# A change to a kernel

A Trainium2 kernel in Tile. Each change is traced through the code before it is run; then its result is given, and at the end why.

## The inputs

From the reference program:

~~~python
D_MODEL = 1024
BATCH = 1
SEQ = 256
DEPTH = 2
CHUNK = 64
MEM_LEN = 256
RET_HEADS = 4
RET_HD = 128
RET_W = RET_HEADS * RET_HD
ROPE_BASE = 10000.0
RWKV_HEADS = 8
RWKV_HD = 64
RWKV_W = RWKV_HEADS * RWKV_HD
W_LORA = 64
A_LORA = 64
G_LORA = 128
RWKV_GN_EPS = 64e-5
XA_HEADS = 4
XA_HD = D_MODEL // XA_HEADS
N_EXPERTS = 16
N_GROUPS = 4
EXPERTS_PER_GROUP = N_EXPERTS // N_GROUPS
TOP_K = 2
D_EXPERT = 512
ALPHA = (2 * DEPTH) ** 0.25
BETA = (8 * DEPTH) ** -0.25
LN_EPS = 1e-5
RET_COLS = 4 * RET_W
RWKV_COLS = 3 * RWKV_W + W_LORA + A_LORA + G_LORA
GATE_COLS = 2 * D_MODEL
N_IN = RET_COLS + RWKV_COLS + GATE_COLS
kernel_name = 'hybrid_retention_rwkv7_memxattn_groupmoe_deepnorm'
~~~

The reference program's inputs, by name, type and shape:

~~~text
x: float32 [1, 256, 1024]
mem: float32 [1, 256, 1024]
ln_in_g: float32 [1024]
ln_in_b: float32 [1024]
router_w: float32 [1024, 16]
router_bias: float32 [16]
w_in: float32 [2, 1024, 5888]
ret_gn_g: float32 [2, 512]
rwkv_mu: float32 [2, 1792]
rwkv_w_up: float32 [2, 64, 512]
rwkv_w0: float32 [2, 512]
rwkv_a_up: float32 [2, 64, 512]
rwkv_a0: float32 [2, 512]
rwkv_g_up: float32 [2, 128, 512]
rwkv_k_k: float32 [2, 512]
rwkv_k_a: float32 [2, 512]
rwkv_r_k: float32 [2, 8, 64]
rwkv_ln_g: float32 [2, 512]
rwkv_ln_b: float32 [2, 512]
w_ret_up: float32 [2, 512, 1024]
w_rwkv_up: float32 [2, 512, 1024]
w_out: float32 [2, 1024, 1024]
ln1_g: float32 [2, 1024]
ln1_b: float32 [2, 1024]
xa_wq: float32 [2, 1024, 1024]
xa_wkv: float32 [2, 1024, 2048]
xa_wo: float32 [2, 1024, 1024]
ln2_g: float32 [2, 1024]
ln2_b: float32 [2, 1024]
moe_w_gate: float32 [2, 16, 1024, 512]
moe_w_up: float32 [2, 16, 1024, 512]
moe_w_down: float32 [2, 16, 512, 1024]
ln3_g: float32 [2, 1024]
ln3_b: float32 [2, 1024]
~~~

## The kernel

This version passes the check below. Parts that the changes do not touch are left out, as marked.

~~~python
import math
from contextlib import ExitStack
from itertools import chain
import numpy as np
import concourse.bass as bass
import concourse.tile as tile
from concourse import mybir
F32 = mybir.dt.float32
F32R = mybir.dt.float32r
BF16 = mybir.dt.bfloat16
I32 = mybir.dt.int32
AF = mybir.ActivationFunctionType
OP = mybir.AluOpType
AX = mybir.AxisListType
PSUM = bass.MemoryType.PSUM
L = 2
S = 256
D = 1024
DK = D // 128
CH = 64
NE = 16
NP = NE // 2
FE = 512
CAP = 64
RET_W = 512
RW_W = 512
RET_COLS = 4 * RET_W
RW_COLS = 3 * RW_W + 256
GATE0 = RET_COLS + RW_COLS
NMORE = 5
NEXTRA = 4
NQ = 0
NM = 1
W2 = 8
NXE = 6
PREP = 6
REST = 3
PREPF = 3
OUTF = 0
FILL = ((3,) * 2 + (2,) * 6 + (2,) * 4 + (0,) * 14,
        (1,) * 2 + (3,) * 6 + (1,) * 4 + (0,) * 14)
ALPHA = float((2 * L) ** 0.25)
LN_EPS = 1e-5
GN_EPS = 64e-5
WSCALE = math.exp(-0.5)
V_MU, V_W0, V_A0, V_KK, V_KA, V_RK, V_LG, V_LB, V_GN = 0, 14, 18, 22, 26, 30, 34, 38, 42
NVEC = 46
# ... lines 48 to 74 left out
    same = ss // CH == tt // CH
    before = ss // CH < tt // CH
# ... lines 77 to 82 left out
    def pack(names):
        off, at = {}, 0
        for k in names:
            off[k] = (at, at + c[k].shape[1])
            at += c[k].shape[1]
        return np.ascontiguousarray(np.concatenate([np.asarray(c[k], np.float32) for k in names], 1)), off
# ... lines 89 to 91 left out
def flat(ap):
    n = len(ap.shape) - 1
    names = " ".join("abcdefg"[:n])
    return ap.rearrange(f"p {names} -> p ({names})") if n > 1 else ap
def DQ(nc):
    return nc.sync
class Build:
    def __init__(self, tc, a, taps=None, layers=L, stop=None):
        self.tc, self.nc, self.a, self.taps, self.layers, self.stop = tc, tc.nc, a, taps or {}, layers, stop
        self.ahead = []
    def tap(self, name, ap):
        if name in self.taps:
            self.nc.sync.dma_start(out=self.taps[name], in_=ap)
    def mm(self, out, lhsT, rhs, start, stop):
        self.nc.tensor.matmul(out, lhsT, rhs, start=start, stop=stop, skip_group_check=True)
    def tr(self, out, in_):
        k = in_.shape[0]
        self.nc.tensor.transpose(out, in_, self.c["ident"][:k, :k])
    def split(self, src, hi, lo, eng=None):
        self.nc.scalar.copy(out=hi, in_=src)
        (eng or self.nc.vector).tensor_sub(out=lo, in0=src, in1=hi)
    def behind(self, ins):
        return self.tc.issue_after(ins.ins)
    def slot(self, shape):
        pool, name, bufs = self.ring[0]
        self.ring = self.ring[1:] + self.ring[:1]
        return pool.tile(shape, F32, name=name, tag=name, bufs=bufs)
    def fetch(self, src, shape):
        raw = self.slot(shape)
        self.nc.sync.dma_start(out=raw, in_=src)
        return raw
    def prefetch(self, pieces):
        for src, shape in pieces:
            self.ahead.append((src, self.fetch(src, shape)))
    def take(self, src, shape):
        if self.ahead:
            want, raw = self.ahead.pop(0)
            assert str(want) == str(src)
        else:
            raw = self.fetch(src, shape)
        return raw
    def weights(self, src, shape):
        raw = self.take(src, shape)
        n = shape[1] // 2
        for j in range(2):
            w = self.wpool.tile([128, 2, n, shape[2]], F32R, name="wh", tag="wh", bufs=self.nhi)
            hi, lo = w[:, 0], w[:, 1]
            self.split(flat(raw[:, j * n:j * n + n, :]), flat(hi), flat(lo))
            yield hi, lo
    def cols(self, w, c0, n=256):
        return self.weights(*self.piece(w, 0, w.shape[0] // 128, c0, n))
    def rows(self, w, k0, nk, c0, n):
        return self.weights(*self.piece(w, k0, nk, c0, n))
    @staticmethod
    def piece(w, k0, nk, c0, n):
        return w.rearrange("(k p) c -> p k c", p=128)[:, k0:k0 + nk, c0:c0 + n], [128, nk, n]
    @staticmethod
    def finish(steps):
        while True:
            try:
                next(steps)
            except StopIteration as e:
                return e.value
    def fill(self, n=1):
        for _ in range(n):
            next(self.filler, None)
    def weave(self, steps, n=1):
        while True:
            try:
                next(steps)
            except StopIteration as e:
                return e.value
            self.fill(n)
    def dense_col(self, ps, w, x, nk):
        xh, xl = x
        n = nk // 2
        for q, (hi, lo) in enumerate(w):
# ... lines 169 to 179 left out
        xh, xl = x
        n = nk // 2
        for q, (hi, lo) in enumerate(w):
# ... lines 183 to 191 left out
    def transposed(self, x, xT=None):
        xT = xT or [self.xt.tile([128, DK, 256], F32R, name=f"xT{i}") for i in range(2)]
        for k in range(0, DK, 2):
            ps = self.tp([128, 2, 2, 128])
            for j in range(2):
                for tb in range(2):
                    self.tr(ps[:, j, tb, :], x[:, tb, (k + j) * 128:(k + j + 1) * 128])
            self.split(flat(ps), flat(xT[0][:, k:k + 2, :]), flat(xT[1][:, k:k + 2, :]))
        return xT
    def root(self, v, shape):
        nc = self.nc
        n = math.prod(shape[1:])
        i = self.small.tile([128, n], I32, name="rti")
        y = self.small.tile([128, n], F32, name="rty")
        e = self.small.tile([128, n], F32, name="rte")
# ... lines 207 to 209 left out
        for _ in range(3):
# ... lines 211 to 214 left out
    def norm(self, g, b, gb=None):
        if gb is None:
            gb = self.slot([128, 2, D])
        self.nc.sync.dma_start(out=gb[:, 0, :], in_=g.partition_broadcast(128))
        self.nc.sync.dma_start(out=gb[:, 1, :], in_=b.partition_broadcast(128))
        return gb
    def layer_norm(self, src, gb, out, eps=LN_EPS):
        nc = self.nc
        st = [self.small.tile([128, 2, 6], F32, name="lnst") for _ in range(2)]
        mv, v, n, e, y = (self.small.tile([128, 2, i], F32, name=f"ln{k}") for k, i in zip("mvney", (2, 1, 1, 1, 1)))
        i = self.small.tile([128, 2], I32, name="lni")
        half = [slice(0, 512), slice(512, 1024)]
        for tb in range(2):
            for j in range(2):
                nc.vector.bn_stats(out=st[tb][:, j, :], in_=src(tb, j))
            nc.vector.bn_aggr(out=mv[:, tb, :], in_=st[tb])
        nc.vector.tensor_scalar(out=v, in0=mv[:, :, 1:2], scalar1=eps, scalar2=None, op0=OP.add)
        nc.vector.tensor_scalar(out=i, in0=flat(v).bitcast(I32), scalar1=1, scalar2=None, op0=OP.logical_shift_right)
        nc.vector.tensor_scalar(out=flat(y).bitcast(I32), in0=i, scalar1=-1, scalar2=0x5f3759df, op0=OP.mult, op1=OP.add)
        nc.vector.tensor_scalar(out=n, in0=v, scalar1=-0.5, scalar2=None, op0=OP.mult)
        for _ in range(3):
            for tb in range(2):
                nc.vector.scalar_tensor_tensor(out=e[:, tb], in0=y[:, tb], scalar=n[:, tb], in1=y[:, tb], op0=OP.mult, op1=OP.mult)
            nc.vector.scalar_tensor_tensor(out=y, in0=e, scalar=1.5, in1=y, op0=OP.add, op1=OP.mult)
        for j, s in enumerate(half):
            for tb in range(2):
                nc.vector.scalar_tensor_tensor(out=out[:, tb, s], in0=src(tb, j), scalar=mv[:, tb, 0:1], in1=gb[:, 0, s],
                                               op0=OP.subtract, op1=OP.mult)
        for j, s in enumerate(half):
            for tb in range(2):
                self.normed = nc.vector.scalar_tensor_tensor(out=out[:, tb, s], in0=out[:, tb, s], scalar=y[:, tb], in1=gb[:, 1, s],
                                                             op0=OP.mult, op1=OP.add)
    def run(self):
        tc, nc, a = self.tc, self.nc, self.a
        with ExitStack() as ctx:
            const = ctx.enter_context(tc.tile_pool(name="const", bufs=1))
            self.wpool = ctx.enter_context(tc.tile_pool(name="weights", bufs=1))
            self.small = ctx.enter_context(tc.tile_pool(name="small", bufs=2))
            self.xp = ctx.enter_context(tc.tile_pool(name="x", bufs=1))
            self.xt = ctx.enter_context(tc.tile_pool(name="xt", bufs=1))
            self.aux = ctx.enter_context(tc.tile_pool(name="aux", bufs=1))
            self.pp = ctx.enter_context(tc.tile_pool(name="psum", bufs=1, space=PSUM))
            self.dram = ctx.enter_context(tc.tile_pool(name="spill", bufs=1, space=bass.MemoryType.DRAM))
            self.spilled = {}
            self.blkin = self.dram.tile([64, 1040], F32, name="blkin")
            self.blkout = self.dram.tile([64, 1040], F32, name="blkout")
            self.nraw, self.nhi, self.nq = 3, 3, 8
            self.ring = [(self.wpool, "raw", self.nraw)] * self.nraw
            cst = const.tile(list(CONST.shape), F32, name="cst")
            nc.sync.dma_start(out=cst[:, 0:128], in_=a["const"][:, 0:128])
            self.ones = const.tile([128, 128], F32, name="ones")
            nc.vector.memset(self.ones, 1.0)
            self.c = {k: cst[:, i:j] for k, (i, j) in COFF.items()}
            self.rw = const.tile([128, DK, 2, NE], F32R, name="rw")
            self.rbias = const.tile([128, NE], F32, name="rbias")
            self.identr = const.tile([128, 128], F32R, name="identr")
# ... lines 271 to 278 left out
    def first(self, fp):
        nc, a = self.nc, self.a
        self.dense_tag = self.turn_tag = "b", 4
        warm = fp.tile([128, 512], BF16, name="warm")
        nc.vector.memset(warm, 1.0)
        mem = fp.tile([128, 2, D], F32, name="mem")
        for tb in range(2):
            nc.sync.dma_start(out=mem[:, tb, :], in_=a["mem"][tb * 128:tb * 128 + 128, :])
        w = a["xa_wkv"][0]
        self.prefetch([self.piece(w, 0, DK, j * 256, 256) for j in range(2)])
        x0 = fp.tile([128, 2, D], F32, name="t")
        for tb in range(2):
            nc.sync.dma_start(out=x0[:, tb, :], in_=a["x"][tb * 128:tb * 128 + 128, :])
        gb = self.norm(a["ln_in_g"], a["ln_in_b"], fp.tile([128, 2, D], F32, name="gb"))
        mT = self.memory(mem)
        ps = self.tp([128, 512])
        for _ in range(W2):
            self.mm(ps, warm[:, 0:128], warm, True, True)
        self.spill_keys(0, mT)
        nc.scalar.copy(out=self.identr, in_=self.c["ident"])
        x = self.xp.tile([128, 2, D], F32, name="x")
        self.layer_norm(lambda tb, j: x0[:, tb, j * 512:j * 512 + 512], gb, x)
        self.tap("ln0", x)
        return x
    def acc(self):
        tag, bufs = self.dense_tag
        return self.pp.tile([128, 2, 256], F32, name="acc", tag=tag, bufs=bufs)
    def rk(self, shape):
        return self.pp.tile(list(shape), F32, name="rk", tag="b", bufs=4)
    def tp(self, shape):
        tag, bufs = self.turn_tag
        return self.pp.tile(list(shape), F32, name="tp", tag=tag, bufs=bufs)
    def nat_steps(self, w, c0, xT):
        ps = [flat(self.acc()) for _ in range(2)]
        for hf in range(2):
            yield from self.dense_nat(ps, self.rows(w, hf * 4, 4, c0, 512), xT, hf * 4, 4, hf == 0, hf == 1)
        return ps
    def nat(self, w, c0, xT):
        return self.finish(self.nat_steps(w, c0, xT))
    def col_steps(self, w, c0, xT, nk):
        ps = self.acc()
        yield from self.dense_col(ps, self.cols(w, c0), xT, nk)
        return ps
    def col(self, w, c0, xT, nk=DK):
        return self.finish(self.col_steps(w, c0, xT, nk))
    def project(self, w, xT, x, g, b):
        nc = self.nc
        gb = self.norm(g, b)
        for jc in range(2):
            ps = self.nat(w, jc * 512, xT)
            for tb in range(2):
                s = slice(jc * 512, jc * 512 + 512)
                nc.vector.scalar_tensor_tensor(out=x[:, tb, s], in0=x[:, tb, s], scalar=ALPHA, in1=ps[tb],
                                               op0=OP.mult, op1=OP.add)
        return gb
    def mixer_cross(self, l, x):
        tc, a, aux = self.tc, self.a, self.aux
        with ExitStack() as ctx:
            mp = ctx.enter_context(tc.tile_pool(name="mix", bufs=1))
            x = self.mixer(l, x, mp, ctx)
        with ExitStack() as ctx:
            self.extra = ExitStack()
            extra = self.extra.enter_context(tc.tile_pool(name="extra", bufs=1))
            self.ring = self.ring + [(extra, "raw4", NEXTRA)] * NEXTRA + ([(aux, "A", 2)] * 2 if l + 1 == self.layers else [])
            cp = ctx.enter_context(tc.tile_pool(name="cross", bufs=1))
            mem = self.cross(l, x, cp)
        return x, mem
    def mixer(self, l, x, mp, ctx):
        tc, nc, a, aux = self.tc, self.nc, self.a, self.aux
        if l == 0:
            with tc.tile_pool(name="first", bufs=1) as fp:
                x = self.first(fp)
        self.turn_tag = "a", 2
        xT = self.transposed(x)
        if l:
            self.dense_tag = self.turn_tag = "b", 4
            self.spill_values(l, self.memory(), 1)
        self.dense_tag, self.turn_tag = ("c", 2), ("a", 2)
        w = a["w_in"][l]
        self.prefetch([self.piece(w, 0, DK, RET_COLS + i, 256) for i in (1536, 512)])
        kept = self.dram.tile([128, 2, D], F32, name="kept")
        nc.gpsimd.dma_start(out=kept, in_=x)
        if l == 0:
            nc.sync.dma_start(out=self.cst[:, 128:], in_=a["const"][:, 128:])
            zero = mp.tile([64, 1040], F32, name="zero", tag="yo")
# ... lines 364 to 366 left out
            rwf = self.small.tile([128, DK, NE], F32, name="rwf", bufs=1)
            nc.sync.dma_start(out=rwf, in_=a["router"])
            self.split(rwf, self.rw[:, :, 0, :], self.rw[:, :, 1, :])
        yo = mp.tile([128, 2, 4, 256], F32, name="yo")
        mc = mp.tile(list(MIXC.shape), F32, name="mixc")
        nc.sync.dma_start(out=mc, in_=a["mixc"])
        self.c.update({k: mc[:, i:j] for k, (i, j) in MOFF.items()})
        vec = mp.tile([128, NVEC], F32, name="vec")
        nc.sync.dma_start(out=vec, in_=a["vecs"][l])
        omm = mp.tile([128, 14], F32, name="omm")
        self.rest = mp.tile([128, 4], F32, name="rest")
# ... lines 378 to 380 left out
        with tc.tile_pool(name="rw", bufs=1) as rw:
            self.rwkv(l, xT, vec, omm, rw, yo[:, 1], self.others(l, xT, vec, mp, aux, yo[:, 0], gates))
        self.finish(self.filler)
        self.tail = ExitStack()
        more = self.tail.enter_context(tc.tile_pool(name="more", bufs=1, side="right"))
        self.ring = self.ring + [(more, "raw2", NMORE)] * NMORE
        lp = ctx.enter_context(tc.tile_pool(name="late", bufs=1))
        xr = lp.tile([128, 2, D], F32, name="xr")
        nc.sync.dma_start(out=xr, in_=kept)
        ys = [lp.tile([128, 2, 4, 256], F32R, name=f"ys{i}") for i in range(2)]
        for i in range(2):
            self.split(flat(yo[:, i]), flat(ys[0][:, i]), flat(ys[1][:, i]))
        mT = [lp.tile([128, 8, 256], F32R, name=f"mT{i}") for i in range(2)]
        for j in range(4):
            parts = []
            for g, up in enumerate((a["w_ret_up"][l], a["w_rwkv_up"][l])):
                pu = self.col(up, j * 256, (ys[0][:, g], ys[1][:, g]), 4)
                sg = aux.tile([128, 2, 256], F32, name="sg", bufs=3)
                nc.vector.tensor_mul(out=flat(sg), in0=flat(pu), in1=flat(gates[g][:, 2 * j:2 * j + 2, :]))
                parts.append(sg)
            m = parts[0]
            nc.vector.tensor_add(out=flat(m), in0=flat(parts[0]), in1=flat(parts[1]))
            self.split(flat(m), flat(mT[0][:, 2 * j:2 * j + 2, :]), flat(mT[1][:, 2 * j:2 * j + 2, :]))
        gb = self.project(a["w_out"][l], mT, xr, a["ln1_g"][l], a["ln1_b"][l])
        x = self.xp.tile([128, 2, D], F32, name="x")
        self.layer_norm(lambda tb, j: xr[:, tb, j * 512:j * 512 + 512], gb, x)
        self.tap("ln1", x)
        return x
    def cross(self, l, x, cp):
# ... lines 410 to 414 left out
        mem = self.memory() if l + 1 < self.layers else None
        kT = cp.tile([128, 8, 256], F32, name="kT", tag="k")
        nc.sync.dma_start(out=kT, in_=self.spilled["k", l])
        vv = cp.tile([128, 2, D], F32, name="vv")
        for jc in range(2):
# ... lines 420 to 425 left out
        qT = cp.tile([128, 8, 256], F32, name="qT", tag="q")
# ... lines 427 to 434 left out
        oT = [cp.tile([128, 8, 256], F32R, name=f"oT{i}", tag=t) for i, t in enumerate("kq")]
# ... lines 436 to 443 left out
    def others(self, l, xT, vec, mp, aux, yo, gates):
        w = self.a["w_in"][l]
        def gate(g, first=0, last=4):
            for j in range(first, last):
                ps = yield from self.col_steps(w, GATE0 + g * 1024 + j * 256, xT, DK)
                self.nc.scalar.activation(flat(gates[g][:, 2 * j:2 * j + 2, :]), flat(ps), AF.Sigmoid)
        rest = yield from self.retention(l, xT, vec, mp, aux, yo)
        gates.append(self.xp.tile([128, 8, 256], F32, name="x"))
        yield from gate(0, 0, REST)
        yield from rest
        yield from gate(0, REST, 4)
        gates.append(aux.tile([128, 8, 256], F32, name="gate", tag="A", bufs=2))
        yield from gate(1)
    def retention(self, l, xT, vec, mp, aux, yo):
        nc, a, c = self.nc, self.a, self.c
        w_in = a["w_in"][l]
        vg = aux.tile([128, 2, 2, 512], F32, name="vg", tag="A", bufs=2)
        v, gs = vg[:, 0], vg[:, 1]
        ps = yield from self.nat_steps(w_in, 2 * 512, xT)
        for tb in range(2):
            nc.scalar.copy(out=v[:, tb, :], in_=ps[tb])
        ps = yield from self.nat_steps(w_in, 3 * 512, xT)
        for tb in range(2):
            nc.scalar.activation(gs[:, tb, :], ps[tb], AF.Sigmoid)
            nc.vector.tensor_mul(out=gs[:, tb, :], in0=ps[tb], in1=gs[:, tb, :])
        qk = aux.tile([128, 2, 4, 256], F32, name="qk", tag="A", bufs=2)
        for i in range(2):
            ps = yield from self.nat_steps(w_in, i * 512, xT)
            for tb in range(2):
                raw = mp.tile([128, 4, 2, 64], F32, name="rq", bufs=2)
                nc.scalar.copy(out=flat(raw), in_=ps[tb])
                o = mp.tile([128, 4, 2, 64], F32, name="rqo")
                cos = c["cos"][:, None, tb * 64:tb * 64 + 64].to_broadcast([128, 4, 64])
                sin = c["sin"][:, None, tb * 64:tb * 64 + 64].to_broadcast([128, 4, 64])
                for half, eng in ((0, nc.vector), (1, nc.gpsimd)):
                    m1 = mp.tile([128, 4, 64], F32, name=f"rm{half}")
# ... lines 480 to 490 left out
    def retained(self, qT, kT, v, gs, vec, mp, yo):
        nc, c = self.nc, self.c
        py = [self.acc().rearrange("p a (b e) -> p (a b) e", b=2) for _ in range(2)]
        for h in range(4):
# ... lines 495 to 497 left out
            st = mp.tile([128, 384], F32, name="rst")
# ... lines 499 to 505 left out
        yn = [mp.tile([128, 512], F32, name="ryn", tag="rq", bufs=2) for _ in range(2)]
        for tb in range(2):
            st = self.small.tile([128, 4, 6], F32, name="gnst")
            mv = self.small.tile([128, 4, 2], F32, name="gnmv")
# ... lines 510 to 512 left out
            v4 = self.small.tile([128, 4], F32, name="gnv")
# ... lines 514 to 530 left out
    def shifted(self, w, c0, xT, vec, omm, mu0, out):
        nc = self.nc
        ps = yield from self.col_steps(w, c0, xT, DK)
        pad = self.aux.tile([128, 2, 257], F32, name="pad", tag="sg", bufs=3)
        nc.gpsimd.memset(pad[:, :, 0:1], 0.0)
        for j in range(2):
            i = mu0 + j
            nc.scalar.activation(pad[:, j, 1:257], ps[:, j, :], AF.Copy, scale=vec[:, V_MU + i:V_MU + i + 1])
            nc.vector.scalar_tensor_tensor(out=out[:, j, :], in0=ps[:, j, :], scalar=omm[:, i:i + 1],
                                           in1=pad[:, j, 0:256], op0=OP.mult, op1=OP.add)
    def rwkv(self, l, xT, vec, omm, rw, yo, others):
        nc, a, c = self.nc, self.a, self.c
        w_in = a["w_in"][l]
        lora = rw.tile([128, 2, 256], F32, name="lora")
        self.finish(self.shifted(w_in, RET_COLS + 1536, xT, vec, omm, 12, lora))
        wa = rw.tile([128, 512], F32, name="wa", bufs=1)
        nc.sync.dma_start(out=wa[0:64, :], in_=a["rwkv_w_up"][l])
        nc.sync.dma_start(out=wa[64:128, :], in_=a["rwkv_a_up"][l])
        nc.scalar.activation(lora[0:64, 0, :], lora[0:64, 0, :], AF.Tanh)
        nc.scalar.activation(lora[:, 1, :], lora[:, 1, :], AF.Sigmoid)
        krv = [[rw.tile([128, 2, 256], F32, name=n, tag=n, bufs=2) for n in ("k", "r", "v")] for _ in range(2)]
        ready = []
        def projected(hf):
            for o, out in zip((512, 0, 1024), krv[hf]):
                yield from self.shifted(w_in, RET_COLS + hf * 256 + o, xT, vec, omm, o // 128 + 2 * hf, out)
            ready.append(hf)
        self.finish(projected(0))
        self.filler = chain(projected(1), others)
        ops = [self.weave(self.rwkv_operands(0, *krv[0], vec, rw, lora, wa), PREPF), None]
        out = iter(())
        for hf in range(2):
            pairs = [self.rwkv_pair(rw, j, *(t[:, j, :] for t in ops[hf][:8])) for j in range(2)]
            prep = self.rwkv_operands(1, *krv[1], vec, rw, lora, wa)
            def steps():
                for _ in range(2):
                    yield [next(p) for p in pairs]
                yield from self.invert(rw)
                yield from zip(*pairs)
            for n, _ in enumerate(steps()):
                self.fill(FILL[hf][n] if n < len(FILL[hf]) else 0)
                next(out, None)
                if hf == 0 and n >= PREP and ops[1] is None:
                    while len(ready) < 2:
                        self.fill()
                    try:
                        next(prep)
                    except StopIteration as e:
                        ops[1] = e.value
            if hf == 0:
                if ops[1] is None:
                    ops[1] = self.finish(prep)
                gu = rw.tile([128, 512], F32, name="gu", tag="wa", bufs=1)
                nc.sync.dma_start(out=gu, in_=a["rwkv_g_up"][l])
            out = self.rwkv_out(hf, ops[hf][0], ops[hf][8], vec, rw, yo, lora, gu)
        self.weave(out, OUTF)
        self.tap("yrwkv", yo)
    def rwkv_operands(self, hf, k, r, v, vec, rw, lora, wa):
        nc, c = self.nc, self.c
        def V(which, j):
            return vec[:, which + 2 * hf + j:which + 2 * hf + j + 1]
        def q(name):
            return rw.tile([128, 2, 256], F32, name=name, tag="q", bufs=self.nq)
        def temp(name):
            return self.aux.tile([128, 2, 256], F32, name=name, tag="sg", bufs=3)
        def keep(name):
            return rw.tile([128, 2, 256], F32, name=name, tag="p", bufs=4)
# ... lines 597 to 610 left out
        P = keep("P")
        nc.scalar.activation(flat(P), flat(cum), AF.Exp, scale=-WSCALE)
        nc.scalar.activation(flat(sw), flat(sw), AF.Exp, scale=-WSCALE)
        nc.scalar.activation(flat(cum), flat(cum), AF.Exp, scale=WSCALE)
# ... lines 615 to 620 left out
        ps = yield from self.head_root(rn, self.tp, 1e-24, None)
# ... lines 622 to 632 left out
        ps = self.tp([128, 512])
# ... lines 634 to 636 left out
    def head_root(self, sq, ps, least, eps):
# ... lines 638 to 642 left out
        v = self.small.tile([128, 2, 4], F32, name="hrv")
# ... lines 644 to 655 left out
    def rwkv_out(self, hf, yT, bonus, vec, rw, yo, lora, gu):
        nc, c = self.nc, self.c
        def V(which, j):
            return vec[:, which + 2 * hf + j:which + 2 * hf + j + 1]
        sq = self.aux.tile([128, 2, 256], F32, name="sq", tag="sg", bufs=3)
        ps = self.rk([128, 512])
# ... lines 662 to 665 left out
        ps = yield from self.head_root(sq, self.rk, None, GN_EPS)
# ... lines 667 to 671 left out
        ps = self.rk([128, 2, 256])
# ... lines 673 to 676 left out
    def invert(self, rw):
        nc = self.nc
        def diagonal(t):
            return t[:, 0:1024].rearrange("p (s t) -> p s t", t=64)[:, :, 0:16]
        m, o = rw.tile([64, 16, 16], F32, name="blkM", tag="xb", bufs=2), rw.tile([64, 16, 16], F32, name="blkO", tag="blkO")
        tmp = rw.tile([64, 15, 15], F32, name="blkT", tag="Yt", bufs=2)
# ... lines 683 to 696 left out
    def matrices(self, t, j, o):
        m = t.rearrange("p r -> (p r)").rearrange("(m r) -> m r", r=4160)
        i = (2 * j + o) * 4
        return m[i:i + 4, 0:4096].rearrange("n (s t) -> s n t", t=64)
    def rwkv_pair(self, rw, pair, kk, al, k, r, v, P, Pm, Pi):
        nc, c = self.nc, self.c
        half = [slice(0, 64), slice(64, 128)]
        def T(name, n, bufs=2, tag=None):
            return rw.tile([128, 4, n], F32, name=name, tag=tag or name, bufs=bufs)
        def ch(t):
            return t.rearrange("p (c t) -> p c t", c=4)
        stk = rw.tile([128, 4, 2, 2, 64], F32, name="stk", bufs=2)
# ... lines 709 to 720 left out
        ps = [self.rk([128, 4, 2, 64]) for _ in half]
# ... lines 722 to 735 left out
        def per(ps, lhsT, rhs):
            for n in range(4):
                for h in half:
                    self.mm(ps[h, n, :], lhsT[h, n, :], rhs[h, n, :], True, True)
# ... lines 740 to 747 left out
        ps = self.rk([128, 4, 64])
        per(ps, st, c["id64"][:, None, :].to_broadcast([128, 4, 64]))
        nc.scalar.copy(out=flat(tt), in_=flat(ps))
        for lv in range(2):
# ... lines 752 to 761 left out
            if lv == 0:
# ... lines 763 to 770 left out
                uv, sv = (rw.tile([128, 4, 2, 64], F32, name=n, bufs=2) for n in ("uv", "sv"))
# ... lines 772 to 784 left out
        for n in range(4):
# ... lines 786 to 788 left out
            gg = rw.tile([128, 64], F32, name="gg", bufs=2)
# ... lines 790 to 809 left out
    def memory(self, there=None):
        nc, a, pool = self.nc, self.a, self.aux
        mT = [pool.tile([128, 8, 256], F32R, name="memT", tag="A", bufs=2) for n in range(2)]
        for k in range(0, DK, 2):
            if there is not None:
                mem = there[:, :, k * 128:k * 128 + 256]
            else:
                mem = pool.tile([128, 2, 256], F32, name="sg", bufs=3)
                nc.sync.dma_start(out=mem, in_=a["mem"].rearrange("(b p) d -> p b d", p=128)[:, :, k * 128:k * 128 + 256])
            ps = self.tp([128, 2, 2, 128])
            for j in range(2):
                for tb in range(2):
                    self.tr(ps[:, j, tb, :], mem[:, tb, j * 128:j * 128 + 128])
            self.split(flat(ps), flat(mT[0][:, k:k + 2, :]), flat(mT[1][:, k:k + 2, :]))
        return mT
    def spill_keys(self, l, mT):
        nc = self.nc
        out = self.spilled["k", l] = self.dram.tile([128, 8, 256], F32, name=f"keys{l}")
        for j in range(4):
            ps = self.col(self.a["xa_wkv"][l], j * 256, mT)
            k = self.aux.tile([128, 2, 256], F32, name="sg", bufs=3)
            nc.scalar.copy(out=k, in_=ps)
            nc.scalar.dma_start(out=out[:, 2 * j:2 * j + 2, :], in_=k)
    def spill_values(self, l, mT, jc):
        nc = self.nc
        out = self.spilled["v", l, jc] = self.dram.tile([128, 2, 512], F32, name=f"values{l}{jc}")
        ps = self.nat(self.a["xa_wkv"][l], D + jc * 512, mT)
        for tb in range(2):
            v = self.aux.tile([128, 512], F32, name="sg", bufs=3)
            nc.scalar.copy(out=v, in_=ps[tb])
            nc.scalar.dma_start(out=out[:, tb, :], in_=v)
    def values(self, l, mT, jc, v):
        ps = self.nat(self.a["xa_wkv"][l], D + jc * 512, mT)
        for tb in range(2):
            self.nc.scalar.copy(out=v[:, tb, :], in_=ps[tb])
    def probs(self, h, qT, kT, lp):
        nc = self.nc
        ps = self.rk([128, 2, 256])
        for tb in range(2):
            for j in range(2):
                self.mm(ps[:, tb, :], qT[:, 2 * h + j, tb * 128:tb * 128 + 128], kT[:, 2 * h + j, :], j == 0, j == 1)
        mx = self.small.tile([128, 2], F32, name="mx")
        nc.vector.tensor_reduce(out=mx, in_=ps, axis=AX.X, op=OP.max)
        nc.vector.tensor_scalar(out=mx, in0=mx, scalar1=-1.0 / 16, scalar2=None, op0=OP.mult)
        pr = lp.tile([128, 2, 256], F32, name="pr", bufs=4)
        sm = self.small.tile([128, 2], F32, name="sm")
        for tb in range(2):
# ... lines 857 to 859 left out
        for tb in range(2):
            nc.vector.tensor_scalar(out=pr[:, tb, :], in0=pr[:, tb, :], scalar1=sm[:, tb:tb + 1], scalar2=None, op0=OP.mult)
        return pr
    def attend(self, h, pr, vv, oT, lp):
# ... lines 864 to 868 left out
        pT = lp.tile([128, 2, 256], F32, name="pT", bufs=2)
        nc.vector.tensor_copy(out=flat(pT), in_=flat(pt))
        po = self.rk([128, 2, 256])
# ... lines 872 to 876 left out
    def route(self, xT, rp, mo, lp):
        nc, c = self.nc, self.c
        def R(name, shape=(128, 2, NE), pool=rp):
            return pool.tile(list(shape), F32, name=name, bufs=1)
        aff = R("aff")
        ps = self.pp.tile([2 * NE, 256], F32, name="g", tag="b", bufs=4)
# ... lines 883 to 886 left out
        big = mo.tile([128, 512], F32, name="big", tag="xe", bufs=NXE)
        lg = big[0:2 * NE, 0:256]
        nc.vector.tensor_copy(out=lg, in_=ps)
        z = self.pp.tile([128, 2, NE], F32, name="g", tag="b", bufs=4)
        for tb in range(2):
# ... lines 892 to 906 left out
        before = R("before", (128, 8, 4))
# ... lines 908 to 922 left out
        ps = self.pp.tile([128, 2, NE], F32, name="g", tag="b", bufs=4)
# ... lines 924 to 933 left out
        cws = mo.tile([128, 2, NE, 2], F32R, name="cws", bufs=1)
# ... lines 935 to 938 left out
        ps = self.pp.tile([1, 1], F32, name="g", tag="b", bufs=4)
        self.mm(ps, ovc, self.ones[:, 0:1], True, True)
        flag = self.small.tile([1, 1], I32, name="flag", bufs=1)
# ... lines 942 to 945 left out
    def moe(self, l, x, mem):
        tc, nc, a, c = self.tc, self.nc, self.a, self.c
        wg, wu, wd = a["moe_w_gate"][l], a["moe_w_up"][l], a["moe_w_down"][l]
        py = [[self.pp.tile([128, 512], F32, name="y", tag="a", bufs=2) for _ in range(2)]]
        with ExitStack() as ctx:
            mo = ctx.enter_context(tc.tile_pool(name="moe", bufs=1))
            with tc.tile_pool(name="route", bufs=1) as rp:
                rx = []
                for k in range(0, DK, 2):
                    ps = self.pp.tile([128, 2, 2, 128], F32, name="g", tag="b", bufs=4)
# ... lines 956 to 958 left out
                    if k % 4 == 0:
                        t = self.wpool.tile([128, 2, 2, 2, 256], F32R, name="rx", tag="wh", bufs=self.nhi)
                    rx.append([t[:, k // 2 % 2, i] for i in range(2)])
                    self.split(flat(ps), flat(rx[-1][0]), flat(rx[-1][1]))
                rank, cws, cover, flag = self.route(rx, rp, mo, self.small)
            xs = [self.xt.tile([128, 2, D], F32R, name=f"xs{i}", tag=f"xT{i}") for i in range(2)]
            for tb in range(2):
                self.split(x[:, tb, :], xs[0][:, tb, :], xs[1][:, tb, :])
            if l + 1 < self.layers:
                self.spill_values(l + 1, mem, 0)
            self.ring = self.ring + [(self.wpool, "wh", self.nhi)] * self.nhi + [(self.xp, "x", 1)] + ([(self.aux, "A", 2)] * 2 if l + 1 < self.layers else [])
            py.append([self.pp.tile([128, 512], F32, name="y", tag="c", bufs=2) for _ in range(2)])
            for tb in range(2):
                for jc in range(2):
                    for i in range(2):
                        self.mm(py[tb][jc], self.identr, xs[i][:, tb, jc * 512:jc * 512 + 512], i == 0, False)
            lists, acts, ys = {}, {}, {}
            step = self.gather(mo, 0, xs, rank, cws, lists)
            self.finish(step)
            for p in range(NP + 2):
                if p < NP:
# ... lines 980 to 982 left out
                    act = mo.tile([128, 512], F32, name="act", bufs=2)
                    for o in range(2):
                        with self.behind(self.onehot) if p == 0 and o == 0 and NM > 0 else ExitStack():
                            ps = self.expert_in(wg[2 * p + o], [t[:, :, 2 * (p % 2) + o] for t in xe])
                        self.halves(mo, ps, act, o)
                        next(step, None)
                    nc.scalar.activation(act, act, AF.Silu)
                    acts[p] = act
                if 1 <= p <= NP:
                    hT = self.expert_mid(mo, acts.pop(p - 1))
                if p < NP:
                    if p >= 2:
                        self.combine(p - 2, ys.pop(p - 2), lists[(p - 2) // 2][1][:, p % 2], py)
                    us = self.aux.tile([128, 512], F32, name="us", tag="sg", bufs=3)
                    for o in range(2):
                        ps = self.expert_in(wu[2 * p + o], [t[:, :, 2 * (p % 2) + o] for t in xe])
                        self.halves(mo, ps, us, o)
                        next(step, None)
                    nc.vector.tensor_mul(out=act, in0=act, in1=us)
                    if p % 2:
                        self.finish(step)
                if 1 <= p <= NP:
                    y = [self.aux.tile([128, 512], F32, name="y", tag="sg", bufs=3) for _ in range(2)]
                    for o in range(2):
                        self.expert_out(mo, wd[2 * p - 2 + o], hT, y, o)
                        if p == NP and o == 0:
                            self.combine(p - 2, ys.pop(p - 2), lists[(p - 2) // 2][1][:, p % 2], py)
                    ys[p - 1] = self.weighed(mo, y, lists[(p - 1) // 2][2][:, (p - 1) % 2:(p - 1) % 2 + 1])
                if p == NP + 1:
                    self.combine(p - 2, ys.pop(p - 2), lists[(p - 2) // 2][1][:, p % 2], py)
        self.extra.close()
        self.ring = [r for r in self.ring if r[1] == "raw2"]
        gb = self.norm(a["ln3_g"][l], a["ln3_b"][l])
        self.ring = [(self.wpool, "raw", self.nraw)] * self.nraw
        if l + 1 < self.layers:
            w = a["xa_wkv"][l + 1]
            self.prefetch([self.piece(w, hf * 4, 4, D + 512, 512) for hf in range(2)])
# ... lines 1020 to 1022 left out
        x = self.xp.tile([128, 2, D], F32, name="x")
        self.layer_norm(lambda tb, j: py[tb][j], gb, x, LN_EPS / ALPHA ** 2)
        self.tail.close()
        self.tap("ln3", x)
        return x
    def gather(self, mo, g, xs, rank, cws, lists):
        nc, c = self.nc, self.c
        oh = mo.tile([128, 2, 4, 64], F32R, name="oh", bufs=1)
# ... lines 1031 to 1033 left out
        def columns(k0):
            t = mo.tile([128, 2, 4, 64], F32, name="xe", tag="xe", bufs=NXE)
            ps = self.pp.tile([128, 2, 4, 64], F32, name="g", tag="b", bufs=4)
# ... lines 1037 to 1041 left out
            if k0 % 4:
                nc.vector.tensor_copy(out=flat(t), in_=flat(ps))
            else:
                nc.scalar.copy(out=flat(t), in_=flat(ps))
            xe.append(t)
# ... lines 1047 to 1049 left out
        ohT = mo.tile([128, 2, 256], F32R, name="ohT", bufs=2)
        ps = self.pp.tile([128, 2, 2, 128], F32, name="g", tag="b", bufs=4)
# ... lines 1052 to 1056 left out
        ps = self.pp.tile([128, 2, 2], F32, name="g", tag="b", bufs=4)
# ... lines 1058 to 1062 left out
        ws = self.small.tile([128, 2], F32, name="ws")
# ... lines 1064 to 1068 left out
    def expert_in(self, w, xe):
        ps = self.pp.tile([128, 512], F32, name="g", tag="b", bufs=4)
        for hf in range(2):
            raw = self.take(*self.piece(w, hf * 4, 4, 0, FE))
            for k in range(0, 4, 2):
                t = xe[hf * 2 + k // 2]
                for j in range(2):
                    self.mm(ps[j * 64:j * 64 + 64, :], t[:, j], raw[:, k + j, :], hf == 0 and k == 0, hf == 1 and k == 2)
        return ps
    def halves(self, mo, ps, out, o):
        h, x = slice(o * 64, o * 64 + 64), slice(64 - o * 64, 128 - o * 64)
        low = mo.tile([128, 512], F32, name="low", bufs=1)
        self.nc.scalar.copy(out=low[h], in_=ps[x])
        self.nc.vector.tensor_add(out=out[h], in0=ps[h], in1=low[h])
    def expert_mid(self, mo, g):
        ps = self.pp.tile([128, 4, 128], F32, name="g", tag="b", bufs=4)
        for f in range(4):
            self.tr(ps[:, f, :], g[:, f * 128:f * 128 + 128])
        hT = mo.tile([128, 4, 128], F32, name="hT", bufs=1)
        self.nc.vector.tensor_copy(out=flat(hT), in_=flat(ps))
        return hT
    def expert_out(self, mo, wd, hT, y, o):
        pd = [self.pp.tile([128, 512], F32, name="g", tag="b", bufs=4) for _ in range(2)]
        for hf in range(2):
            raw = self.take(*self.piece(wd, hf * 2, 2, 0, D))
            for jc in range(2):
                for j in range(2):
                    self.mm(pd[jc][j * 64:j * 64 + 64, :], hT[:, hf * 2 + j, o * 64:o * 64 + 64], raw[:, j, jc * 512:jc * 512 + 512], hf == 0, hf == 1)
        for jc in range(2):
            self.halves(mo, pd[jc], y[jc], o)
    def weighed(self, mo, y, ws):
        nc = self.nc
        out = []
        for jc in range(2):
            yh = mo.tile([128, 512], F32R, name="yh", bufs=2)
            yl = mo.tile([128, 512], F32R, name="yl", bufs=2)
            nc.scalar.activation(yh, y[jc], AF.Copy, scale=ws)
            nc.vector.scalar_tensor_tensor(out=yl, in0=y[jc], scalar=ws, in1=yh, op0=OP.mult, op1=OP.subtract)
            out.append((yh, yl))
        return out
    def combine(self, p, y, ohT, py):
        for jc in range(2):
            for tb in range(2):
                o = ohT[:, tb * 128:tb * 128 + 128]
                self.mm(py[tb][jc], o, y[jc][0], False, False)
                self.mm(py[tb][jc], o, y[jc][1], False, p == NP - 1)
    def overflow(self, l, xs, py, cover):
        tc, nc, a = self.tc, self.nc, self.a
        pp = self.pp
        with tc.tile_pool(name="ov", bufs=1) as op:
            x = op.tile([128, 2, D], F32, name="ox")
            nc.vector.tensor_add(out=flat(x), in0=flat(xs[0]).bitcast(F32), in1=flat(xs[1]).bitcast(F32))
            xT = op.tile([128, DK, 256], F32, name="oxT")
            for k in range(0, DK, 2):
                ps = pp.tile([128, 2, 2, 128], F32, name="otp", tag="b", bufs=4)
                for j in range(2):
                    for tb in range(2):
                        self.tr(ps[:, j, tb, :], x[:, tb, (k + j) * 128:(k + j + 1) * 128])
                nc.scalar.copy(out=flat(xT[:, k:k + 2, :]), in_=flat(ps))
            with tc.For_i(0, NE, 1) as e:
                wd = op.tile([128, 4, D], F32, name="owd")
                nc.sync.dma_start(out=wd, in_=a["moe_w_down"][l].rearrange("e (k p) f -> e p k f", p=128)[bass.ds(e, 1)].rearrange("o p k f -> (o p) k f"))
                cf = op.tile([128, 2, 1], F32, name="ocf")
                nc.vector.tensor_copy(out=cf, in_=cover[:, :, bass.ds(e, 1)])
                hT = op.tile([128, 4, 256], F32, name="ohT")
                for fh in range(2):
                    w = []
                    for n in ("moe_w_gate", "moe_w_up"):
                        wt = op.tile([128, DK, FE // 2], F32, name="ow" + n[-2:])
                        nc.sync.dma_start(out=wt, in_=a[n][l].rearrange("e (k p) f -> e p k f", p=128)[bass.ds(e, 1)].rearrange("o p k f -> (o p) k f")[:, :, fh * 256:fh * 256 + 256])
                        w.append(wt)
                    for f in range(2):
                        s = slice(f * 128, f * 128 + 128)
                        pg = pp.tile([128, 2, 256], F32, name="og", tag="b", bufs=4)
                        for i in range(2):
                            for k in range(DK):
                                self.mm(pg[:, i, :], w[i][:, k, s], xT[:, k, :], k == 0, k == DK - 1)
                        nc.scalar.activation(hT[:, 2 * fh + f, :], pg[:, 0, :], AF.Silu)
                        nc.vector.tensor_mul(out=hT[:, 2 * fh + f, :], in0=hT[:, 2 * fh + f, :], in1=pg[:, 1, :])
                for tb in range(2):
                    for jc in range(2):
                        s = slice(jc * 512, jc * 512 + 512)
                        po = pp.tile([128, 512], F32, name="oo", tag="b", bufs=4)
                        for f in range(4):
                            self.mm(po, hT[:, f, tb * 128:tb * 128 + 128], wd[:, f, s], f == 0, f == 3)
                        o = self.aux.tile([128, 512], F32, name="oy", tag="sg", bufs=3)
                        nc.scalar.activation(o, po, AF.Copy, scale=cf[:, tb, :])
                        nc.vector.tensor_add(out=py[tb][jc], in0=py[tb][jc], in1=o)
_WHOLE = ["x", "mem", "ln_in_g", "ln_in_b", "router_w", "router_bias", "w_in", "rwkv_w_up", "rwkv_a_up", "rwkv_g_up",
          "w_ret_up", "w_rwkv_up", "w_out", "ln1_g", "ln1_b", "xa_wq", "xa_wkv", "xa_wo", "ln2_g", "ln2_b",
          "moe_w_gate", "moe_w_up", "moe_w_down", "ln3_g", "ln3_b"]
_VECS = ["rwkv_mu", "rwkv_w0", "rwkv_a0", "rwkv_k_k", "rwkv_k_a", "rwkv_r_k", "rwkv_ln_g", "rwkv_ln_b", "ret_gn_g"]
def layout(inputs):
    arr = {n: np.ascontiguousarray(inputs[n]) for n in _WHOLE}
    arr["x"] = arr["x"].reshape(S, D)
    arr["mem"] = arr["mem"].reshape(256, D)
    cols = [np.asarray(inputs[n]).reshape(L, -1, 128) for n in _VECS]
    arr["vecs"] = np.ascontiguousarray(np.concatenate(cols, 1).transpose(0, 2, 1))
    arr["router"] = np.ascontiguousarray(arr.pop("router_w").reshape(DK, 128, NE).transpose(1, 0, 2))
    arr["const"], arr["mixc"] = CONST, MIXC
    return arr
def kernel(**inputs):
    import concourse.bacc as bacc
    from concourse.bass_utils import run_bass_kernel_spmd
    nc = bacc.Bacc("TRN2", target_bir_lowering=False, num_devices=1)
    arrays, a = {}, {}
    for n, v in layout(inputs).items():
        arrays[f"in_{n}_dram"] = v
        a[n] = nc.dram_tensor(f"in_{n}_dram", v.shape, mybir.dt.from_np(v.dtype), kind="ExternalInput").ap()
    a["out"] = nc.dram_tensor("out_0_dram", (S, D), F32, kind="ExternalOutput").ap()
# ... lines 1179 to 1183 left out
~~~

## The check

Each version is built for the chip and then run in the instruction-level simulator with its race detector on. The run must end, and the outputs must be finite and agree with the reference within bounds. A version can fail by a data race, a semaphore race, a deadlock, NaN or inf, wrong values, a read of memory that it has not written, or a refusal by the build. The simulator fills memory that was never written with NaN and refuses most reads of bytes that still belong to an earlier tile. Tile gives a tile its slot at its first write; tiles of one tag take their slots in the order in which the code first writes them, while other ready work may be reordered; a deadlock over slots is found when the kernel is built.

## Change 1, to the kernel above

~~~diff
--- before.py
+++ after.py
@@ -1,6 +1,6 @@
 import math
 from contextlib import ExitStack
-from itertools import chain
+from itertools import chain, cycle
 import numpy as np
 import concourse.bass as bass
 import concourse.tile as tile
@@ -350,9 +350,6 @@
                 x = self.first(fp)
         self.turn_tag = "a", 2
         xT = self.transposed(x)
-        if l:
-            self.dense_tag = self.turn_tag = "b", 4
-            self.spill_values(l, self.memory(), 1)
         self.dense_tag, self.turn_tag = ("c", 2), ("a", 2)
         w = a["w_in"][l]
         self.prefetch([self.piece(w, 0, DK, RET_COLS + i, 256) for i in (1536, 512)])
@@ -382,7 +379,7 @@
             self.rwkv(l, xT, vec, omm, rw, yo[:, 1], self.others(l, xT, vec, mp, aux, yo[:, 0], gates))
         self.finish(self.filler)
         self.tail = ExitStack()
-        more = self.tail.enter_context(tc.tile_pool(name="more", bufs=1, side="right"))
+        more = self.more = self.tail.enter_context(tc.tile_pool(name="more", bufs=1, side="right"))
         self.ring = self.ring + [(more, "raw2", NMORE)] * NMORE
         lp = ctx.enter_context(tc.tile_pool(name="late", bufs=1))
         xr = lp.tile([128, 2, D], F32, name="xr")
@@ -831,13 +828,36 @@
             nc.scalar.copy(out=k, in_=ps)
             nc.scalar.dma_start(out=out[:, 2 * j:2 * j + 2, :], in_=k)
     def spill_values(self, l, mT, jc):
+        self.finish(self.spill_steps(l, mT, jc))
+    def spill_steps(self, l, mT, jc, early=0):
         nc = self.nc
         out = self.spilled["v", l, jc] = self.dram.tile([128, 2, 512], F32, name=f"values{l}{jc}")
-        ps = self.nat(self.a["xa_wkv"][l], D + jc * 512, mT)
+        w, c0 = self.a["xa_wkv"][l], D + jc * 512
+        if early:
+            ps = [flat(self.acc()) for _ in range(2)]
+            ws = []
+            for q, h in enumerate(chain(*(self.rows(w, hf * 4, 4, c0, 512) for hf in range(2)))):
+                ws.append((q, h))
+                if q < early:
+                    self.values_part(ps, *ws.pop(0), mT)
+            yield
+            for h in ws:
+                self.values_part(ps, *h, mT)
+        else:
+            ps = yield from self.nat_steps(w, c0, mT)
         for tb in range(2):
             v = self.aux.tile([128, 512], F32, name="sg", bufs=3)
             nc.scalar.copy(out=v, in_=ps[tb])
             nc.scalar.dma_start(out=out[:, tb, :], in_=v)
+    def values_part(self, ps, q, w, mT):
+        (hi, lo), (xh, xl) = w, mT
+        for tb in range(2):
+            t = slice(tb * 128, tb * 128 + 128)
+            for i in range(2):
+                k = 2 * q + i
+                self.mm(ps[tb], xh[:, k, t], hi[:, i, :], k == 0, False)
+                self.mm(ps[tb], xh[:, k, t], lo[:, i, :], False, False)
+                self.mm(ps[tb], xl[:, k, t], hi[:, i, :], False, k == DK - 1)
     def values(self, l, mT, jc, v):
         ps = self.nat(self.a["xa_wkv"][l], D + jc * 512, mT)
         for tb in range(2):
@@ -966,7 +986,7 @@
                 self.split(x[:, tb, :], xs[0][:, tb, :], xs[1][:, tb, :])
             if l + 1 < self.layers:
                 self.spill_values(l + 1, mem, 0)
-            self.ring = self.ring + [(self.wpool, "wh", self.nhi)] * self.nhi + [(self.xp, "x", 1)] + ([(self.aux, "A", 2)] * 2 if l + 1 < self.layers else [])
+            self.ring = self.ring + [(self.wpool, "wh", self.nhi)] * self.nhi + [(self.xp, "x", 1)]
             py.append([self.pp.tile([128, 512], F32, name="y", tag="c", bufs=2) for _ in range(2)])
             for tb in range(2):
                 for jc in range(2):
@@ -1009,17 +1029,23 @@
                             self.combine(p - 2, ys.pop(p - 2), lists[(p - 2) // 2][1][:, p % 2], py)
                     ys[p - 1] = self.weighed(mo, y, lists[(p - 1) // 2][2][:, (p - 1) % 2:(p - 1) % 2 + 1])
                 if p == NP + 1:
+                    self.ring = [(self.wpool, "raw", self.nraw)] * self.nraw
+                    if l + 1 < self.layers:
+                        self.dense_tag = "b", 4
+                        w = a["xa_wkv"][l + 1]
+                        self.prefetch([self.piece(w, hf * 4, 4, D + 512, 512) for hf in range(2)])
+                        values = self.spill_steps(l + 1, mem, 1, 1)
+                        next(values)
                     self.combine(p - 2, ys.pop(p - 2), lists[(p - 2) // 2][1][:, p % 2], py)
         self.extra.close()
-        self.ring = [r for r in self.ring if r[1] == "raw2"]
+        self.ring = [(self.more, "raw2", NMORE)]
         gb = self.norm(a["ln3_g"][l], a["ln3_b"][l])
         self.ring = [(self.wpool, "raw", self.nraw)] * self.nraw
-        if l + 1 < self.layers:
-            w = a["xa_wkv"][l + 1]
-            self.prefetch([self.piece(w, hf * 4, 4, D + 512, 512) for hf in range(2)])
         n = nc.values_load(flag[0:1, 0:1], min_val=0, max_val=2 * S)
         with tc.If(n > 0):
             self.overflow(l, xs, py, cover)
+        if l + 1 < self.layers:
+            next(values, None)
         x = self.xp.tile([128, 2, D], F32, name="x")
         self.layer_norm(lambda tb, j: py[tb][j], gb, x, LN_EPS / ALPHA ** 2)
         self.tail.close()
@@ -1116,11 +1142,12 @@
         tc, nc, a = self.tc, self.nc, self.a
         pp = self.pp
         with tc.tile_pool(name="ov", bufs=1) as op:
+            places = cycle([pp.tile([128, 512], F32, name="ops", tag="b", bufs=4) for _ in range(2)])
             x = op.tile([128, 2, D], F32, name="ox")
             nc.vector.tensor_add(out=flat(x), in0=flat(xs[0]).bitcast(F32), in1=flat(xs[1]).bitcast(F32))
             xT = op.tile([128, DK, 256], F32, name="oxT")
             for k in range(0, DK, 2):
-                ps = pp.tile([128, 2, 2, 128], F32, name="otp", tag="b", bufs=4)
+                ps = next(places).rearrange("p (a b c) -> p a b c", a=2, b=2)
                 for j in range(2):
                     for tb in range(2):
                         self.tr(ps[:, j, tb, :], x[:, tb, (k + j) * 128:(k + j + 1) * 128])
@@ -1139,7 +1166,7 @@
                         w.append(wt)
                     for f in range(2):
                         s = slice(f * 128, f * 128 + 128)
-                        pg = pp.tile([128, 2, 256], F32, name="og", tag="b", bufs=4)
+                        pg = next(places).rearrange("p (a b) -> p a b", a=2)
                         for i in range(2):
                             for k in range(DK):
                                 self.mm(pg[:, i, :], w[i][:, k, s], xT[:, k, :], k == 0, k == DK - 1)
@@ -1148,7 +1175,7 @@
                 for tb in range(2):
                     for jc in range(2):
                         s = slice(jc * 512, jc * 512 + 512)
-                        po = pp.tile([128, 512], F32, name="oo", tag="b", bufs=4)
+                        po = next(places)
                         for f in range(4):
                             self.mm(po, hT[:, f, tb * 128:tb * 128 + 128], wd[:, f, s], f == 0, f == 3)
                         o = self.aux.tile([128, 512], F32, name="oy", tag="sg", bufs=3)
~~~

### Trace

1. The hunks in order.
 - The import gains `cycle`.
 - `mixer` drops `self.spill_values(l, self.memory(), 1)` for l=1 and its `dense_tag`/`turn_tag` setting.
 - `self.more` names the pool "more".
 - `spill_values` becomes `finish(spill_steps(...))`. `spill_steps` with `early` uses two `acc` tiles, "wh" tiles and `values_part`.
 - The expert ring loses two `(self.aux, "A", 2)` entries for l=0.
 - At p == NP+1 the ring becomes "raw", two pieces are prefetched, and `next(values)` runs before the last `combine`.
 - The norm ring is `[(self.more, "raw2", NMORE)]`.
 - The old prefetch goes, and `next(values, None)` follows the If.
 - `overflow` takes its PSUM from two cycled "b" tiles.

2. Who supplies values for layer 1? The removed block made `spilled["v", 1, 1]`. It is now made in layer 0's moe by `spill_steps(l + 1, mem, 1, 1)`, with the key `self.spilled["v", l, jc]` set at the first `next`. `values10` still comes from `spill_values(l + 1, mem, 0)`. The DRAM names `values10` and `values11` stay distinct. The reader in `cross` is partly left out, but the key and the [128, 2, 512] shape are unchanged, and Tile orders the read of the spill tile after the two DMAs.

3. Do the bytes of `mem` survive? `mem` is the `memT` pair, tag "A", bufs=2, written in layer 0's `cross`. Formerly the expert ring could hand those slots to weights after jc=0.
 - The new line `self.ring = self.ring + [(self.wpool, "wh", self.nhi)] * self.nhi + [(self.xp, "x", 1)]` removes that.
 - `mixer_cross` adds "A" to the ring only when `l + 1 == self.layers`, so not in layer 0.
 - The next printed "A" tile is `vg` in layer 1's retention, written after the last `values_part`. Both slots stay with `memT`, and nothing waits on them in between.

4. Prefetch and take. p runs 0..9, and at p=9 neither `p < NP` nor `1 <= p <= NP` holds, so only the new lines and `combine` run.
 - The prefetched pieces are `piece(w, hf*4, 4, D+512, 512)`. `rows(w, hf * 4, 4, c0, 512)` with c0 = 1024+512 builds the same ones, so the string assert holds for hf=0 and 1.
 - Lines 980 to 982 are left out. Each printed `take` consumes what it pops, and the old code likewise prefetched right after the experts.
 - Two of three "raw" slots are used, and their earlier readers are expert matmuls issued before.
 - The queue is empty again after q=3, so layer 1's `w_in` prefetch is taken in order.

5. The "wh" slots: nhi is 3, but four halves are produced, three of them stored. Is there a slot deadlock?
 - q=0: the tile is split, appended, then `if q < early` pops it and issues its 12 matmuls.
 - q=1 and q=2: tiles in the other two slots, kept.
 - q=3: its first write needs q=0's slot. That slot's readers are the 12 matmuls already issued, which need only the `acc` banks and `memT`.
 - Live at the yield: q=1, 2, 3, exactly three slots. No "wh" tile is requested between the yield and the second `next`, since `norm` draws on "raw2" and `overflow` on pool "ov", "b" and "sg". The count closes with none to spare.

6. Indices of `values_part`. `weights` yields n = 4//2 = 2 rows of k per half, so half q covers k = 2q and 2q+1. q=0 gives 0, 1; q=2 gives 4, 5; q=3 gives 6, 7. `xh[:, k, t]` is [128, 128], `hi[:, i, :]` is [128, 512], and the output is one flat `acc` of 512 fp32, one bank. The three products hi·hi, hi·lo and lo·hi give the usual split result. Both operands are F32R, legal for TensorE.

7. Accumulation over the If. Start is true only at k == 0 of the hi product, once per `ps[tb]`. The Trainium skill's PSUM page says a first matmul clears bits over its whole bank and written quadrants. Each `acc` fills its own bank, and the last combine and the overflow matmuls write other tiles. So the bits set at q=0 remain when q=1..3 add after the If, whether or not the branch ran.

8. PSUM banks. Tags "a" 2, "c" 2 and "b" 4 make eight banks. The four `py` tiles hold "a" and "c". The two `acc` tiles, with `self.dense_tag = "b", 4`, take two "b" slots; the expert "g" tiles have their readers (`halves`) issued earlier. `places` needs the other two. Could a third be requested in overflow? Every former `pp.tile` there now goes through `next(places)`, so the total is four of four. After the second `next` the `acc` tiles are copied out and released, and layer 1 sees four free.

9. The cycle inside the loop. Four groups of transposes use places 0, 1, 0, 1 before `For_i`, so both first writes are outside the loop and inside the If. The body uses four `pg` and four `po`, and each trip starts at place 0 as traced. A reuse such as the third `pg` waits for the Silu and multiply on the first by tile dependency, and the language's back edge is a full barrier. The views fit: 2·2·128 = 512 and 2·256 = 512. `cycle` is imported.

10. `dense_tag` left at "b": layer 1's `mixer` sets `turn_tag` to ("a", 2) before `transposed`, which calls only `tp`, then resets `dense_tag` to ("c", 2) before any `acc`. In the last layer the tag is untouched. `values` is defined and used under the same condition, and `next(values, None)` absorbs the StopIteration.

11. The norm's slot. `[(self.more, "raw2", NMORE)]` has the same pool, tag and bufs as the filtered list. `self.more` is open until `self.tail.close()`, after `layer_norm` has used `gb`. `extra.close()` now comes after the ring has already left "raw4", and no later fetch names it.

12. The spill's tail. The two `v` tiles use aux "sg", bufs 3, [128, 512], of the size already used there. Earlier "sg" tiles (`y`, `us`, `oy`) have had their readers issued before. ScalarE reads PSUM and writes SBUF, then a DMA issued from ScalarE stores from SBUF; both are legal. No new SBUF tag or size is added, so no sum is needed.

13. Weighing. No fault appeared. The riskiest access is the fourth "wh" half with three slots, closed by `if q < early: self.values_part(ps, *ws.pop(0), mT)`. Next are the two `acc` banks open over the If, closed by `places` limiting overflow to two "b" tiles. What remains is how the scheduler treats an accumulation that spans the conditional; `py` already spans it as a live tile. The forecast is that the check is met.

Verdict before the run: it passes the check (chance of passing: 85 in 100).

### Result

The version passed the check. It also gave the right result on a Trainium2 chip.

## Why change 1 passed

A near version deadlocked:

~~~text
DeadlockException: Deadlock detected!
Tile otp_5962 (needed by I-5955, BassTileConditionalBlock from kernel.py::1045) is waiting for a slot of tag 'b' of pool 'psum' (bufs=4); only 2 of that tag's slots are held (by acc_5902, acc_5903), but this control-flow block can't start until as many are free as its body uses.
Tile wh_6351 (needed by I-6352, InstTensorCopy from kernel.py::111) is waiting for a slot of tag 'wh' (without tag= or offset=, a tile's tag is its name) of pool 'weights' (bufs=3); all of that tag's slots are held by wh_6252, wh_6279, wh_6324.
[cut]
~~~

From that version to this one:

~~~diff
--- before.py
+++ after.py
@@ -1,5 +1,5 @@
 import math
 from contextlib import ExitStack
-from itertools import chain
+from itertools import chain, cycle
 import numpy as np
 import concourse.bass as bass
@@ -1143,9 +1143,10 @@
         pp = self.pp
         with tc.tile_pool(name="ov", bufs=1) as op:
+            places = cycle([pp.tile([128, 512], F32, name="ops", tag="b", bufs=4) for _ in range(2)])
             x = op.tile([128, 2, D], F32, name="ox")
             nc.vector.tensor_add(out=flat(x), in0=flat(xs[0]).bitcast(F32), in1=flat(xs[1]).bitcast(F32))
             xT = op.tile([128, DK, 256], F32, name="oxT")
             for k in range(0, DK, 2):
-                ps = pp.tile([128, 2, 2, 128], F32, name="otp", tag="b", bufs=4)
+                ps = next(places).rearrange("p (a b c) -> p a b c", a=2, b=2)
                 for j in range(2):
                     for tb in range(2):
@@ -1166,5 +1167,5 @@
                     for f in range(2):
                         s = slice(f * 128, f * 128 + 128)
-                        pg = pp.tile([128, 2, 256], F32, name="og", tag="b", bufs=4)
+                        pg = next(places).rearrange("p (a b) -> p a b", a=2)
                         for i in range(2):
                             for k in range(DK):
@@ -1175,5 +1176,5 @@
                     for jc in range(2):
                         s = slice(jc * 512, jc * 512 + 512)
-                        po = pp.tile([128, 512], F32, name="oo", tag="b", bufs=4)
+                        po = next(places)
                         for f in range(4):
                             self.mm(po, hT[:, f, tb * 128:tb * 128 + 128], wd[:, f, s], f == 0, f == 3)
~~~

The easiest place to break is tag "b" (bufs=4) across `with tc.If(n > 0)`. `next(values)` takes two `acc` tiles there, and they stay live until `next(values, None)` after the block, so two slots remain.

The message states the rule for slots that the body's tiles do not hold yet: a control-flow block cannot start until as many of a tag are free as its body uses. In the near version `otp`, `og` and `oo` each called `pp.tile(..., tag="b", bufs=4)`. The message shows `acc_5902` and `acc_5903` holding two slots and the block waiting for `otp_5962`, so the body wanted more than the two left. The `acc` tiles are released only by the copies after the block, whose "sg" tiles are first written after the overflow's "oy" tiles of tag "sg" inside it, so the cycle closes when the kernel is built and nothing reaches a chip. The `wh_6351` line is likely a consequence; the output is cut.

Here `places = cycle([pp.tile(...) for _ in range(2)])` makes the body's demand exactly two, and every former allocation is `next(places)`. Two held plus two wanted is four. The original kernel kept the three `pp.tile` names of the overflow, all of tag "b", safely because it held no `acc` over the If.

The other tight count also fits: early=1 leaves halves 1, 2 and 3 in the three "wh" slots, and half 0 is consumed before half 3 is written.

The trace in hindsight. The forecast was right. Step 8 decided it, counting two `acc` plus two `places` as four of four "b" slots, and step 9 confirmed that the body takes no more. Neither states the message's rule that the block needs its slots free before it starts; the slot total alone gave the same answer. Step 13 ranks the "wh" count above this one, while the near run failed on "b". The pass settles the doubt in step 13 about an accumulation left open over the conditional, for this kernel and the path that its inputs took; the chip run gave the right result too. Step 4 leans on left-out lines for the queue of prefetched pieces.

To carry over. When a change holds pool tiles across a Tile conditional, add those held slots to all the other slots of that tag that the block's body uses, since the block needs these others free before it can start.
